# A change to a kernel

A Trainium2 kernel in Tile. Each change is traced through the code before it is run; then its result is given, and at the end why.

## The inputs

From the reference program:

~~~python
D_MODEL = 1024
BATCH = 1
SEQ = 512
DEPTH = 1
GRID_W = 64
CTX_LEN = 256
EPS = 1e-6
N_MOD = 6
GDN_HEADS = 8
GDN_DK = 128
GDN_DV = 128
GDN_CONV = 5
GDN_CHUNK = 64
DT_MIN = 0.001
DT_MAX = 0.1
GDN_QKV_W = GDN_HEADS * (2 * GDN_DK + GDN_DV)
MLA_HEADS = 8
MLA_Q_LORA = 384
MLA_KV_LORA = 256
MLA_NOPE = 128
MLA_ROPE = 64
MLA_V = 128
MLA_QK = MLA_NOPE + MLA_ROPE
Q_BLOCK = 128
ROPE_THETA = 10000.0
ROPE_AXIS = MLA_ROPE // 2
ROPE_FREQS = ROPE_AXIS // 2
D_FF = 4 * D_MODEL
N_BRANCH = 2
IN_SPLITS = (GDN_QKV_W, GDN_HEADS * GDN_DV, 2 * GDN_HEADS, 2 * GDN_HEADS,
             MLA_Q_LORA, MLA_KV_LORA, MLA_ROPE, N_BRANCH * D_MODEL)
IN_COLS = sum(IN_SPLITS)
kernel_name = 'hybrid_gdn_mla_dit_layer'
_drawn_inputs = setup_inputs
def setup_inputs(seed: int = 0) -> dict:
    key = jax.random.key(seed)
    ks = jax.random.split(key, 24)
    D = D_MODEL
    def nrm(k, shape, scale):
        return jax.random.normal(k, shape, jnp.float32) * scale
    def gain(k, n):
        return 1.0 + nrm(k, (DEPTH, n), 0.02)
    dt = jnp.exp(jax.random.uniform(ks[9], (DEPTH, 2, GDN_HEADS), jnp.float32,
                                    minval=math.log(DT_MIN), maxval=math.log(DT_MAX)))
    return {
        'x': nrm(ks[0], (BATCH, SEQ, D), 1.0),
        'c': nrm(ks[1], (BATCH, D), 1.0),
        'ctx': nrm(ks[2], (BATCH, CTX_LEN, D), 1.0),
        'c_ctx': nrm(ks[3], (D,), 1.0),
        'w_mod': nrm(ks[4], (DEPTH, D, N_MOD * D), D ** -0.5),
        'b_mod': nrm(ks[5], (DEPTH, N_MOD * D), 0.01),
        'norm_attn': gain(ks[6], D),
        'norm_mlp': gain(ks[7], D),
        'w_in': nrm(ks[8], (DEPTH, D, IN_COLS), D ** -0.5),
        'conv_qkv': nrm(ks[10], (DEPTH, GDN_CONV, GDN_QKV_W), GDN_CONV ** -0.5),
        'gdn_a_log': jnp.log(jax.random.uniform(ks[11], (DEPTH, 2, GDN_HEADS), jnp.float32, minval=1.0, maxval=16.0)),
        'gdn_dt_bias': dt + jnp.log(-jnp.expm1(-dt)),
        'gdn_out_norm': gain(ks[12], GDN_DV),
        'mla_q_a_norm': gain(ks[13], MLA_Q_LORA),
        'mla_kv_a_norm': gain(ks[14], MLA_KV_LORA),
        'w_uq': nrm(ks[15], (DEPTH, MLA_Q_LORA, MLA_HEADS * MLA_QK), MLA_Q_LORA ** -0.5),
        'w_ukv': nrm(ks[16], (DEPTH, MLA_KV_LORA, MLA_HEADS * (MLA_NOPE + MLA_V)), MLA_KV_LORA ** -0.5),
        'q_norm': gain(ks[17], MLA_QK),
        'k_norm': gain(ks[18], MLA_QK),
        'w_branch_gdn': nrm(ks[19], (DEPTH, GDN_HEADS * GDN_DV, D), (GDN_HEADS * GDN_DV) ** -0.5),
        'w_branch_mla': nrm(ks[20], (DEPTH, MLA_HEADS * MLA_V, D), (MLA_HEADS * MLA_V) ** -0.5),
        'w_out': nrm(ks[21], (DEPTH, D, D), D ** -0.5),
        'w_mlp_in': nrm(ks[22], (DEPTH, D, D_FF), D ** -0.5),
        'w_mlp_out': nrm(ks[23], (DEPTH, D_FF, D), 0.5 * D_FF ** -0.5),
    }
def setup_inputs(seed=0):
    import zlib
    import numpy as np
    out = dict(_drawn_inputs(seed))
    spreads = {}
    factors = {'b_mod': 4.212,
     'norm_attn': 7.325,
     'norm_mlp': 21.55,
     'gdn_out_norm': 24.088,
     'mla_q_a_norm': 8.0,
     'mla_kv_a_norm': 23.646,
     'q_norm': 8.0,
     'k_norm': 8.0}
    for name, (base, spread) in spreads.items():
        noise = np.random.default_rng([zlib.crc32(name.encode()), seed]).standard_normal(out[name].shape)
        drawn = base * np.exp(spread * noise) if base else spread * noise
        out[name] = jnp.asarray(drawn.astype(out[name].dtype))
    for name, factor in factors.items():
        out[name] = (out[name] * factor).astype(out[name].dtype)
    return out
~~~

## The kernel

This version passes the check below. Parts that the changes do not touch are left out, as marked.

~~~python
from contextlib import ExitStack
import concourse.bass as bass
import concourse.tile as tile
from concourse import mybir
from concourse._compat import with_exitstack
F32 = mybir.dt.float32
F32R = mybir.dt.float32r
AF = mybir.ActivationFunctionType
ALU = mybir.AluOpType
AX = mybir.AxisListType
PSUM = bass.MemoryType.PSUM
DRAM = bass.MemoryType.DRAM
P = 128
LOW = 1000000
AHEAD = 100
KT = 8
NL = 512
NC = 256
NT = NL + NC
H = 8
EPS = 1e-6
NE = 32
KEEP = 4
MASKS = {}
SMALL = (("cc", 16), ("b_mod", 48), ("n_attn", 8), ("n_mlp", 8), ("conv", 120), ("a_log", 16), ("dt_bias", 16),
         ("o_norm", 1), ("qa_norm", 3), ("kva_norm", 2))
ROWS = (("kn_row", 192), ("rope_c", 256), ("rope_s", 256))
EARLY = ("le", "ge", "gt", "lt", "ones") + tuple(n for n, _ in ROWS)
# ... lines 29 to 54 left out
    res = []
# ... lines 56 to 67 left out
def f32(ap):
    return ap.bitcast(F32)
@with_exitstack
def tile_layer(ctx, tc, I, out, stop=None, dbg=None):
# ... lines 72 to 76 left out
    def bc(ap, shape):
        return ap.to_broadcast(shape)
    cst = ctx.enter_context(tc.tile_pool(name="cst", bufs=1, reuse_waits="tile"))
    wp = ctx.enter_context(tc.tile_pool(name="wp", bufs=2, reuse_waits="tile", side="right"))
    ps = ctx.enter_context(tc.tile_pool(name="ps", bufs=1, reuse_waits="tile", space=PSUM))
    dr = ctx.enter_context(tc.tile_pool(name="dr", bufs=1, space=DRAM))
    banks = {"d": 2, "t": 1, "p": 2, "c": 2, "e": 1}
    def bank(tag):
        return ps.tile([P, 512], F32, tag=tag, name=tag, bufs=banks[tag])
    def v4(t):
        return t.rearrange("p (a b) -> p a b", b=128)
    hpool = tc.tile_pool(name="hp", bufs=1, reuse_waits="tile", side="right")
    hp = hpool.__enter__()
    hTh = hp.tile([P, KT, NL], F32R, name="hTh")
    hTl = hp.tile([P, KT, NL], F32R, name="hTl")
    cTh = hp.tile([P, KT, NC], F32R, name="cTh")
    cTl = hp.tile([P, KT, NC], F32R, name="cTl")
    stpool = tc.tile_pool(name="st", bufs=1, reuse_waits="tile")
    st = stpool.__enter__()
    xt = st.tile([P, KT, NL], F32, name="xt")
    ct = st.tile([P, KT, NC], F32, name="ct")
    epool = tc.tile_pool(name="ep", bufs=1, reuse_waits="tile", side="right")
    ep = epool.__enter__()
    mk = cst.tile([P, I["masks"].shape[1]], F32, name="mk")
    mk2 = ep.tile([P, I["early"].shape[1]], F32, name="mk2")
    def M(n):
        lo, hi = MASKS[n]
        return (mk2 if n in EARLY else mk)[:, lo:hi]
# ... lines 105 to 116 left out
    expt = cst.tile([P, 2, 16], F32, name="expt")
    pool.memset(expt[:, 0, :], -0.5)
    pool.memset(expt[:, 1, :], 0.5)
    onesf = cst.tile([P, P], F32, name="onesf")
    pool.memset(onesf, 1.0)
    def power(out_ap, in_ap, n, half):
        e = expt[:, 1 if half else 0, 0:n]
        pool.tensor_tensor(out_ap, in_ap, e, ALU.pow)
    convh = cst.tile([P, 24, 5], F32, name="convh")
    act.mul(convh, conv, 0.5)
    onh = cst.tile([P, 1], F32, name="onh")
    act.mul(onh, onorm, 0.5)
    def ahead():
        return tc.high_priority(offset=AHEAD)
    def low():
        return tc.high_priority(offset=-LOW)
    WN = 512
    def wchunk(src, nk=KT, n=P, eng=dve, keep=None):
        step = min(nk, WN // n)
        res = []
        for k in range(0, nk, step):
            wf = wp.tile([P, WN], F32, tag="wf", name="wf", bufs=4)[:, :step * n]
            if keep is None:
                wh = wp.tile([P, WN], F32R, tag="wh", name="wh", bufs=3)[:, :step * n]
                wl = wp.tile([P, WN], F32R, tag="wl", name="wl", bufs=3)[:, :step * n]
            else:
                wh = keep.tile([P, WN], F32R, tag="kh", name="kh", bufs=2 * KEEP)
                wl = keep.tile([P, WN], F32R, tag="kl", name="kl", bufs=2 * KEEP)
            nc.sync.dma_start(wf.rearrange("p (k n) -> p k n", k=step), src[:, k:k + step])
            act.copy(wh, wf)
            eng.tensor_tensor(wl, wf, f32(wh), ALU.subtract)
            res += [(wh[:, n * i:n * i + n], wl[:, n * i:n * i + n]) for i in range(step)]
        return res
    def mm3(po, lh, ll, rh, rl, first, last):
        pe.matmul(po, lh, rh, start=first, stop=False)
        pe.matmul(po, lh, rl, start=False, stop=False)
        pe.matmul(po, ll, rh, start=False, stop=last)
    def split_sb(full, hi, lo):
        act.copy(hi, full)
        dve.tensor_tensor(lo, full, f32(hi), ALU.subtract)
    sil = ep.tile([P, KT, 32], F32, name="sil")
    pool.memset(sil, 0.0)
    th = cst.tile([P, KT, 2], F32, name="th")
    act.activation(th, ccol, AF.Tanh, scale=0.5)
    chalf = cst.tile([P, KT, 2], F32, name="chalf")
    dve.tensor_scalar(chalf, ccol, 0.5, None, op0=ALU.mult)
    silc = cst.tile([P, KT, 2], F32, name="silc")
    dve.scalar_tensor_tensor(silc, th, 1.0, chalf, ALU.add, ALU.mult)
    act.copy(sil[:, :, 0:2], silc)
    mcol = cst.tile([P, 6, KT, 2], F32, name="mcol")
    def strips(po, ws, kt):
        for j, w in enumerate(ws):
            pe.matmul(po[32 * j:32 * j + 32, :], sil[:, kt, :], w, start=(kt == 0), stop=(kt == KT - 1),
                      skip_group_check=True)
    def gemv_step(q, acc, kt, ws):
        n = 1024 // len(ws)
        sc = silc[:, kt, 0:1]
        for i, w in enumerate(ws):
            c = slice(n * i, n * i + n)
            nc.sync.dma_start(w, I["w_mod"][q - 2, kt][:, c])
            if kt == 0:
                dve.tensor_scalar(acc[:, c], w, sc, None, op0=ALU.mult)
            else:
                dve.scalar_tensor_tensor(acc[:, c], w, sc, acc[:, c], ALU.mult, ALU.add)
    def gemv_end(q, acc, tag):
        pt = bank(tag)[:, 0:8]
        for j in range(8):
            pe.matmul(pt[:, j:j + 1], acc[:, 128 * j:128 * j + 128], onesf[:, 0:1], start=True, stop=True)
        dve.tensor_tensor(mcol[:, q, :, 0], pt, bmod[:, 8 * q:8 * q + 8], ALU.add)
    amod = cst.tile([P, KT, 2], F32, name="amod")
    amlp = cst.tile([P, KT, 1], F32, name="amlp")
    ghalf = cst.tile([P, KT, 1], F32, name="ghalf")
    d_cq = dr.tile([P, 3, NL], F32, name="d_cq")
    d_kv = dr.tile([P, 2, NT], F32, name="d_kv")
    d_kr = dr.tile([P, NT], F32, name="d_kr")
    d_z = dr.tile([8, P, NL], F32, name="d_z")
    d_y = dr.tile([P, 8, NL], F32, name="d_y")
    d_gate = dr.tile([16, P, NL], F32, name="d_gate")
    sskr = cst.tile([P, 6], F32, name="sskr")
    natpool = tc.tile_pool(name="nat", bufs=1, reuse_waits="tile", side="right")
    natw = natpool.__enter__()
    lg = natw.tile([P, 6, 32], F32, name="lg")
    kro = natw.tile([P, 6, 64], F32, name="kro")
    def hblk(b, kt):
        if b < 2:
            return cTh[:, kt, 128 * b:128 * b + 128], cTl[:, kt, 128 * b:128 * b + 128]
        b -= 2
        return hTh[:, kt, 128 * b:128 * b + 128], hTl[:, kt, 128 * b:128 * b + 128]
    order = (0, 4, 1, 5, 2, 6, 3, 7)
    def natural(pos, kts, ws):
        for kt, (w,) in zip(kts, ws):
            for b, po in pos:
                mm3(po, *hblk(b, kt), *w, kt == order[0], kt == order[-1])
    def spill(piece, b, po, tag):
        w = 256 if piece == 1 else 384
        src = po[:, 32:288] if piece == 1 else po
        ss = natw.tile([P, 2], F32, tag="nss", name="ss", bufs=2)
        junk = natw.tile([P, 384], F32, tag="njunk", name="junk")
        raw = natw.tile([P, 384], F32, tag="nraw", name="raw", bufs=4)
# ... lines 216 to 220 left out
        res = natw.tile([P, 3, P], F32, tag="nres", name="nres", bufs=2)
# ... lines 222 to 229 left out
    wmpool = tc.tile_pool(name="wm", bufs=8, reuse_waits="tile")
    wmp = wmpool.__enter__()
    def rms(t, n, r, tag):
        nb = n // P
        pss = bank(tag)
        sacc = st.tile([P, n], F32, tag=f"acc{r}", name="acc")
        act.activation(sacc, t[:, 0, :], AF.Square)
        for kt in range(1, KT):
            sq = st.tile([P, NL], F32, tag="sq", name="sq", bufs=2)[:, :n]
# ... lines 239 to 242 left out
        var = st.tile([P, 4], F32, tag="var", name="var", bufs=2)[:, :nb]
        rs = st.tile([P, 4], F32, tag="rs", name="rs", bufs=2)[:, :nb]
        dve.tensor_scalar(var, pss[:, 0:nb], 1.0 / 1024, EPS, op0=ALU.mult, op1=ALU.add)
        power(rs, var, nb, False)
        dg = st.tile([P, 4, P], F32, tag="dg", name="dg", bufs=2)[:, :nb, :]
        dve.tensor_tensor(dg, bc(ident.unsqueeze(1), [P, nb, P]), bc(rs.unsqueeze(2), [P, nb, P]), ALU.mult)
        po = bank(tag)[:, :n]
        for b in range(nb):
            pe.matmul(po[:, 128 * b:128 * b + 128], onesf, dg[:, b, :], start=True, stop=True)
        rb = st.tile([P, n], F32, tag=f"acc{r}", name="rb")
# ... lines 253 to 257 left out
    def modulation(qf):
        po = pm[:, 128 * qf:128 * qf + 128]
        for k2 in range(0, KT, 2):
            wm = wmp.tile([P, 2, 512], F32, tag="wm", name="wm")
# ... lines 262 to 264 left out
        rows = st.tile([P, P], F32, tag="rows", name="rows")
# ... lines 266 to 273 left out
    def modulate(kt, t, n, rb, hh, hl, r):
        u = st.tile([P, n], F32, tag=f"full{r}", name="full", bufs=2)
        sh = mcol[:, 0, kt, r:r + 1]
        dve.scalar_tensor_tensor(u, t[:, kt, :], amod[:, kt, r:r + 1], rb, ALU.mult, ALU.mult)
        act.activation(hh[:, kt, :], u, AF.Identity, bias=sh)
        dve.scalar_tensor_tensor(hl[:, kt, :], u, sh, f32(hh[:, kt, :]), ALU.add, ALU.subtract)
# ... lines 280 to 285 left out
        for kt in kts:
# ... lines 287 to 291 left out
        for kt in kts:
# ... lines 293 to 297 left out
    maskr = cst.tile([P, 2, P], F32R, name="maskr")
# ... lines 299 to 302 left out
    for (b, po) in pos1:
        act.copy(lg[:, b, :], po[:, 0:32])
        act.copy(kro[:, b, :], po[:, 288:352])
        junk = natw.tile([P, 384], F32, tag="njunk", name="junk")
        act.activation(junk[:, :64], po[:, 288:352], AF.Square, accum_out=sskr[:, b:b + 1])
        spill(1, b, po, "c")
    beta = cst.tile([P, 6, 2, 8], F32, name="beta")
    egc = cst.tile([P, 6, 2, 8], F32, name="egc")
    negc = cst.tile([P, 6, 2, 8], F32, name="negc")
    ekd = cst.tile([P, 6, 2, 8], F32, name="ekd")
    egl = cst.tile([P, 6, 2, 8], F32, name="egl")
    ghi = cst.tile([P, 6, 16], F32R, name="ghi")
    glo = cst.tile([P, 6, 16], F32R, name="glo")
    with tc.tile_pool(name="gt", bufs=1, reuse_waits="tile", side="right") as gt:
# ... lines 317 to 320 left out
        ea = gt.tile([P, 16], F32, name="ea")
        act.activation(ea, alog, AF.Exp)
        dx = gt.tile([P, 6, 16], F32, name="dx")
        dve.tensor_tensor(dx, lg[:, :, 16:32], bc(dtb.unsqueeze(1), [P, 6, 16]), ALU.add)
        ab = gt.tile([P, 6, 16], F32, name="ab")
        act.activation(ab, dx, AF.Abs)
        e = gt.tile([P, 6, 16], F32, name="e")
        act.activation(e, ab, AF.Exp, scale=-1.0)
        u = gt.tile([P, 6, 16], F32, name="u")
# ... lines 330 to 332 left out
        z = gt.tile([P, 6, 16], F32, name="z")
        dve.tensor_tensor(z, u, u, ALU.mult)
        ln = gt.tile([P, 6, 16], F32, name="ln")
# ... lines 336 to 340 left out
        g = gt.tile([P, 6, 16], F32, name="g")
# ... lines 342 to 352 left out
    for kt in order:
        natural(pos0, (kt,), [wchunk(I["w_nat"][:, kt:kt + 1, 0:384], 1, 384)])
    kw = natw.tile([P, 6, 64], F32, tag="njunk", name="kw")
    krd = natw.tile([P, 6, 2, 64], F32, tag="krd", name="krd")
# ... lines 357 to 360 left out
    krt = natw.tile([P, NT], F32, tag="krt", name="krt")
# ... lines 362 to 367 left out
    for b, po in pos0:
# ... lines 369 to 371 left out
    gpool = tc.tile_pool(name="gp", bufs=1, reuse_waits="tile")
    gp = gpool.__enter__()
    gxpool = tc.tile_pool(name="gx", bufs=1, reuse_waits="tile")
    gx = gxpool.__enter__()
    gypool = tc.tile_pool(name="gy", bufs=1, reuse_waits="tile")
    gy = gypool.__enter__()
    def project(chunk, with_ctx):
        pl = bank("d")
        pc = bank("d")[:, :NC] if with_ctx else None
        for k0 in (0, 4):
            for kt in range(k0, k0 + 4):
                mm3(pl, *chunk[kt], hTh[:, kt, :], hTl[:, kt, :], kt == 0, kt == KT - 1)
            if with_ctx:
                for kt in range(k0, k0 + 4):
                    mm3(pc, *chunk[kt], cTh[:, kt, :], cTl[:, kt, :], kt == 0, kt == KT - 1)
        return pl, pc
    GAP = 2
    NG = NT + GAP
    raw = gx.tile([P, NG + 2 * GAP], F32, name="raw")
# ... lines 391 to 393 left out
    def at(b):
        return 128 * b + (GAP if b >= 2 else 0)
    def convolve(pl, pc, ch, dst):
# ... lines 397 to 407 left out
        if pc is not None:
            pool.memset(raw[:, GAP + NC:GAP + NC + GAP], 0.0)
    def transposes(src, nb, tag):
        res = []
        b = 0
        while b < nb:
            n = min(4, nb - b)
            t = bank(tag)
            for q in range(n):
                c = at(b + q) if nb == 6 else 128 * (b + q)
                pe.transpose(t[:, 128 * q:128 * q + 128], src[:, c:c + 128], ident)
            res.append((t, b, n))
            b += n
        return res
    def gdn_in(pr):
        kT = gp.tile([P, 2, NG], F32, tag="kT", name="kT", bufs=2)
        qT = gp.tile([P, 2, NL], F32, tag="qT", name="qT", bufs=2)
        kn = gp.tile([P, 2, 6, P], F32, tag="kn", name="kn", bufs=2)
        vn = gp.tile([P, 2, 6, P], F32, tag="vn", name="vn", bufs=2)
        ssq = gp.tile([P, 2, 6], F32, tag="ssq", name="ssq", bufs=2)
        ssk = gp.tile([P, 2, 6], F32, tag="ssk", name="ssk", bufs=2)
        nk = gp.tile([P, 2, 6], F32, tag="nk", name="nk", bufs=2)
        r2 = gp.tile([P, 2, 6], F32, tag="r2", name="r2", bufs=2)
        junk = gx.tile([P, P], F32, tag="junk", name="junk")
# ... lines 432 to 442 left out
        res = (kT, qT, kn, vn, ssq, ssk, nk, r2)
        for h in range(2):
            hd = 2 * pr + h
            vT = gx.tile([P, NG], F32, tag="vT", name="vT")
# ... lines 447 to 462 left out
    Sx = gy.tile([P, 3, 4, 4, 32], F32, name="Sx")
    for g in range(3):
        pool.memset(Sx[:, g], 0.0)
    V2 = [gy.tile([P, 4, P], F32, name=f"V{i}") for i in range(2)]
    for t in V2:
        pool.memset(t, 0.0)
    off = gy.tile([P, 12, P], F32, name="off")
    for c0 in range(0, 12, 4):
        pool.memset(off[:, c0:c0 + 4, :], 0.0)
    def flat(t):
        return t.rearrange("p a b -> p (a b)")
    def gdn_gram(pr, ops):
        kT, qT, kn, vn, ssq, ssk, nk, r2 = ops
        h0 = 2 * pr
        br2 = gp.tile([P, 6, 2, 2], F32, tag="br2", name="br2", bufs=2)
        bkd = gp.tile([P, 6, 2, 2], F32, tag="bkd", name="bkd", bufs=2)
        sA = gx.tile([P, 6, 2, 2], F32, tag="sA", name="sA")
# ... lines 480 to 484 left out
        A = gp.tile([P, 12, P], F32, tag="A", name="A", bufs=2)
        QK = gp.tile([P, 8, P], F32, tag="QK", name="QK", bufs=2)
        for b2 in range(3):
            pg = bank("e")
            for bb in range(2):
                b = 2 * b2 + bb
                rr = []
                for d in range(2):
                    for src in (ghi, glo):
                        t = gx.tile([P, 2, P], F32R, tag=f"rh{len(rr)}", name="rh")
# ... lines 495 to 502 left out
            if b2 == 0:
                gam = gx.tile([P, 4, P], F32, tag="Bt", name="gam", bufs=2)
# ... lines 505 to 507 left out
            Bt = gx.tile([P, 4, P], F32, tag="Bt", name="Bt", bufs=2)
# ... lines 509 to 520 left out
        dA = dr.tile([12, 2, P, 32], F32, tag="dA", name="dA", bufs=2)
        Dc, DT = (gx.tile([P, 4, P], F32, tag="Bt", name="Da", bufs=2).rearrange("p a b -> p (a b)")[:, 0:384]
# ... lines 523 to 529 left out
    def gdn_prep(pr, ops, gram):
        kT, qT, kn, vn, ssq, ssk, nk, r2 = ops
        A, QK, br2, bkd, dA = gram
        dB = dr.tile([12, 2, P, 32], F32, tag="dB", name="dB", bufs=2)
        dC = dr.tile([P, 768], F32, tag="dC", name="dC", bufs=2)
        pt = gy.tile([96, 32, 32], F32, tag="pt", name="pt")
        act.dma_start(flat(pt), dA.rearrange("c q (d a) b -> (c q d) (a b)", d=4))
        def neighbours(n, fill):
            for d in range(P // n):
                q = slice(n * d, n * d + n)
                e = slice(n * (d ^ 1), n * (d ^ 1) + n)
                if fill:
                    pool.tensor_copy(off[q, :, e], A[q, :, e])
                else:
                    pool.memset(off[q, :, e], 0.0)
        neighbours(64, False)
        neighbours(32, True)
        for k in range(NE - 2, 0, -1):
            w = NE - 1 - k
            tu = gy.tile([96, 384], F32, tag="tu", name="tu")
# ... lines 550 to 553 left out
        Dc = gy.tile([P, 12, 32], F32, tag="Dc", name="D1")
        D2 = gy.tile([P, 12, 32], F32, tag="DT", name="D2")
# ... lines 556 to 560 left out
        Q = gy.tile([P, 1024], F32, tag="pt", name="Q")
# ... lines 562 to 572 left out
        E = A
        T2 = gy.tile([P, 12, 32], F32, tag="tu", name="T2")
        dve.transpose(flat(T2), flat(D2))
        dve.tensor_tensor(Dc, Dc, bc(M("up").unsqueeze(1), [P, 12, 32]), ALU.mult)
        dve.tensor_tensor(T2, T2, bc(M("lo").unsqueeze(1), [P, 12, 32]), ALU.mult)
        dve.tensor_tensor(Dc, Dc, T2, ALU.add)
        DT = gy.tile([P, 12, 32], F32, tag="DT", name="DT")
# ... lines 580 to 582 left out
        R = gy.tile([P, 12, 32], F32, tag="tu", name="R")
        S2 = gy.tile([P, 12, 2, 32], F32, tag="S2", name="S2")
        R2 = gy.tile([P, 12, 2, 32], F32, tag="R2", name="R2")
        def expand(eng, t, src):
            eng.tensor_tensor(t, bc(src.unsqueeze(2), [P, 12, 2, 32]),
                              bc(M("s2").rearrange("p (e b) -> p e b", e=2).unsqueeze(1), [P, 12, 2, 32]), ALU.mult)
# ... lines 589 to 599 left out
        G = Qk[:, :, 0]
        U = Q[:, 768:960].rearrange("p (g e b) -> p g e b", g=3, e=2)
        dve.transpose(U, Qk[:, :, 1, :, 0, :])
        for r, src, m in ((1, G[:, :, :, 1, :], "up"), (0, U, "li")):
# ... lines 604 to 611 left out
        W = gy.tile([P, 3, 4, 32], F32, tag="tu", name="W")
# ... lines 613 to 628 left out
        def wide():
            return [bank("p")[:, 0:64 * n].rearrange("p (c b) -> p c b", c=n) for n in (8, 4)]
# ... lines 631 to 643 left out
        for i, cs in enumerate((slice(0, 8), slice(8, 12))):
# ... lines 645 to 647 left out
    def gdn_chain(pr, ops, prep):
# ... lines 649 to 651 left out
        ob = gp.tile([P, 2, 4, P], F32, tag="ob", name="ob")
        S_ = [None, None]
        order = ([0, 1, 2, 3, 4, 5], [1, 0, 5, 4, 3, 2])
        seen = set()
        def tri(src, d, tag):
            t = gp.tile([P, 2, P], F32, tag=tag, name=tag, bufs=2)
            sgn = 1 if d == 0 else -1
            pool.affine_select(t, src, pattern=[[0, 2], [sgn, P]], compare_op=ALU.is_ge, fill=0.0, base=0,
                               channel_multiplier=-sgn)
            return t
        def two(tag):
            return gp.tile([P, 2, P], F32, tag=tag, name=tag, bufs=2)
        def pair_bank(tag="c"):
            return bank(tag).rearrange("p (s h n) -> p s h n", s=2, h=2)
        D = range(2)
        HH = range(2)
# ... lines 668 to 744 left out
    def gdn_out(pr, res):
        ob, ssq = res
        h0 = 2 * pr
        so = gp.tile([P, 2, 4], F32, tag="so", name="so")
        junk = gp.tile([P, 2, P], F32, tag="y", name="y", bufs=2)[:, 0, :]
        rq = gp.tile([P, 2, 4], F32, tag="rq", name="rq")
        f = gp.tile([P, 2, 4], F32, tag="f", name="f")
# ... lines 752 to 761 left out
        for h in range(2):
# ... lines 763 to 766 left out
            tz = gp.tile([P, NL], F32, tag="sz", name="sz")
# ... lines 768 to 770 left out
    def gate_chunk(i):
        pz, _ = project(wchunk(I["w_gate"][i]), False)
        tz = gy.tile([P, NL], F32, tag="tanh", name="tg")
        act.activation(tz, pz, AF.Tanh, scale=0.5)
        nc.sync.dma_start(d_gate[i], tz)
    def z_chunk(hd):
        pz, _ = project(wchunk(I["w_z"][hd]), False)
        tz = gy.tile([P, NL], F32, tag="tanh", name="tz")
        act.activation(tz, pz, AF.Tanh, scale=0.5)
        dve.scalar_tensor_tensor(tz, tz, 1.0, pz, ALU.add, ALU.mult)
        nc.sync.dma_start(d_z[hd], tz)
# ... lines 782 to 784 left out
    def fill(pr):
        for kind, i in fills[pr]:
            if kind == "z":
                z_chunk(i)
            else:
                gate_chunk(i)
# ... lines 791 to 811 left out
    lpool = tc.tile_pool(name="lp", bufs=1, reuse_waits="tile", side="right")
    lp = lpool.__enter__()
    rows = lp.tile([P, 896], F32, name="rows")
# ... lines 815 to 819 left out
    cqh = lp.tile([P, 3, NL], F32R, name="cqh")
    cql = lp.tile([P, 3, NL], F32R, name="cql")
    ckh = lp.tile([P, 2, NT], F32R, name="ckh")
    ckl = lp.tile([P, 2, NT], F32R, name="ckl")
    mrpool = tc.tile_pool(name="mr", bufs=1, reuse_waits="tile", side="right")
    mr = mrpool.__enter__()
    krx = lp.tile([P, NT], F32R, name="krx")
    for src, th_, tl_, nk, w in ((d_cq, cqh, cql, 3, 128), (d_kv, ckh, ckl, 2, 256)):
        for c0 in range(0, src.shape[2], w):
            c = slice(c0, c0 + w)
            raw = wp.tile([P, WN], F32, tag="wf", name="raw", bufs=4)[:, :nk * w]
# ... lines 831 to 833 left out
    raw = mr.tile([P, NT], F32, tag="raw", name="raw")
# ... lines 835 to 837 left out
    ym = [gp.tile([P, 2, NL], F32, tag=t, name="ym", bufs=2) for t in ("qT", "qT", "QK", "QK")]
    mpool = tc.tile_pool(name="mp", bufs=1, reuse_waits="tile")
    mp = mpool.__enter__()
    def split_ps(src, hi, lo):
        act.copy(hi, src)
        dve.tensor_tensor(lo, src, f32(hi), ALU.subtract)
    turn = [0]
    def pbank(pr):
        turn[0] += 1
        return bank("tece"[turn[0] % 4] if pr else "tdd"[turn[0] % 3])
    def queries(pr):
        uk = wchunk(I["w_uq"][pr], 3, 384)
        qn = mr.tile([P, 1536], F32, tag="qn", name="qn").rearrange("p (a h n) -> p a h n", a=4, h=2)
        ssq = mr.tile([P, 4, 2], F32, tag="ssq", name="ssq")
        junk = mr.tile([P, 256], F32, tag="rsw", name="junk")
# ... lines 853 to 861 left out
        sc = mp.tile([P, 4, 2], F32, tag="sc", name="sc", bufs=2)
        dve.tensor_scalar(ssq, ssq, 1.0, 192 * EPS, op0=ALU.mult, op1=ALU.add)
        power(sc.rearrange("p a b -> p (a b)"), ssq.rearrange("p a b -> p (a b)"), 8, False)
        qr = mr.tile([P, 1024], F32, tag="qr", name="qr").rearrange("p (h a b c) -> p h a b c", h=2, a=4, b=2)
        for h in range(2):
            rope(nc, mr, qr[:, h, :, 0, :], qn[:, :, h, 128:192], ropec, ropes)
            act.copy(qr[:, h, :, 1, :], qr[:, h, :, 0, :])
        return qn, qr, sc
    def operands(pr, h, qs, late=False):
        qn, qr, sc = qs
        uk = wchunk(I["w_ukv"][2 * pr + h], 2, 256)
        kn = mr.tile([P, 6, P], F32, tag="kn", name="kn", bufs=2)
        v2 = gp.tile([P, 2, 6, P], F32R, tag="A", name="v2", bufs=2)
        ssk = mr.tile([P, 6], F32, tag="ssk", name="ssk", bufs=2)
        rk = mr.tile([P, 6], F32, tag="rk", name="rk", bufs=2)
        junk = mr.tile([P, 128], F32, tag="junk", name="junk2")
        for b2 in range(3):
            po = pbank(pr or late).rearrange("p (a n) -> p a n", a=2)
            for bb in range(2):
                c = slice(256 * b2 + 128 * bb, 256 * b2 + 128 * bb + 128)
                for k in range(2):
                    mm3(po[:, bb], ckh[:, k, c], ckl[:, k, c], *uk[k], k == 0, k == 1)
            bs = slice(2 * b2, 2 * b2 + 2)
            for bb in range(2):
                act.activation(junk, po[:, bb, 0:128], AF.Square, accum_out=ssk[:, 2 * b2 + bb:2 * b2 + bb + 1])
# ... lines 887 to 889 left out
        dve.tensor_scalar(ssk, ssk, 1.0 / 192, EPS, op0=ALU.mult, op1=ALU.add)
        power(rk, ssk, 6, False)
        qh = mp.tile([P, NL], F32R, tag="qh", name="qh", bufs=2)
        ql = mp.tile([P, NL], F32R, tag="ql", name="ql", bufs=2)
        qrh = mp.tile([P, NL], F32R, tag="qrh", name="qrh", bufs=2)
        qrl = mp.tile([P, NL], F32R, tag="qrl", name="qrl", bufs=2)
# ... lines 896 to 901 left out
        rkt = mr.tile([6, P], F32, tag="rkt", name="rkt", bufs=2)
        act.copy(rkt, t)
        d_rk = dr.tile([6, P], F32, tag="d_rk", name="d_rk", bufs=2)
        act.dma_start(d_rk, rkt)
        rkb = mp.tile([P, NT], F32, tag="rkb", name="rkb", bufs=2)
        nc.sync.dma_start(rkb, bc(d_rk.rearrange("b p -> (b p)").unsqueeze(0), [P, NT]))
        t = pbank(pr or late)
        for b in range(4):
            pe.transpose(t[:, 128 * b:128 * b + 128], qr[:, h, b].rearrange("p a b -> p (a b)"), ident)
        split_ps(t, qrh, qrl)
        kh = mp.tile([P, NT], F32R, tag="kh", name="kh", bufs=2)
        kl = mp.tile([P, NT], F32R, tag="kl", name="kl", bufs=2)
        for b0, n in ((0, 4), (4, 2)):
            c = slice(128 * b0, 128 * (b0 + n))
            t = pbank(pr or late)[:, :128 * n]
            for b in range(n):
                pe.transpose(t[:, 128 * b:128 * b + 128], kn[:, b0 + b, :], ident)
            split_ps(t, kh[:, c], kl[:, c])
        return qh, ql, qrh, qrl, kh, kl, rkb, v2[:, 0], v2[:, 1], sc
    def attention(pr, h, ops):
        qh, ql, qrh, qrl, kh, kl, rkb, vh, vl, sc = ops
        for q2 in range(2):
            pth = gp.tile([P, 2 * NG], F32R, tag="kT", name="pth", bufs=2)[:, 0:1536]
            pth = pth.rearrange("p (a b) -> p a b", a=6)
            ptl = gp.tile([P, 6, 256], F32R, tag="kn", name="ptl", bufs=2)
            for qq in range(2):
                qb = 2 * q2 + qq
                c = slice(128 * qb, 128 * qb + 128)
                mx = mp.tile([P, 4], F32, tag="mx", name="mx", bufs=3)
                pr_ = gp.tile([P, 2, NT], F32, tag="vn", name="pp", bufs=2)
                sx = pr_[:, 1, :]
                pr_ = pr_[:, 0, :]
                for kk in range(2):
                    s = bank("d")[:, :384]
                    ks = slice(384 * kk, 384 * kk + 384)
                    mm3(s, qh[:, c], ql[:, c], kh[:, ks], kl[:, ks], True, False)
                    pe.matmul(s, qrh[:, c], krx[:, ks], start=False, stop=False)
                    pe.matmul(s, qrl[:, c], krx[:, ks], start=False, stop=True)
                    dve.tensor_tensor_reduce(sx[:, ks], s, rkb[:, ks], 1.0, mx[:, 0:1] if kk else -3.0e38,
                                             ALU.mult, ALU.max, accum_out=mx[:, kk:kk + 1])
                dve.scalar_tensor_tensor(mx[:, 3:4], mx[:, 1:2], -1.0, sc[:, qb, h:h + 1], ALU.mult, ALU.mult)
                sm = mp.tile([P, 4], F32, tag="sm", name="sm", bufs=3)
# ... lines 944 to 953 left out
            for b in range(6):
                mm3(po, vh[:, b, :], vl[:, b, :], pth[:, b, :], ptl[:, b, :], b == 0, b == 5)
            act.copy(ym[pr][:, h, 256 * q2:256 * q2 + 256], po)
    qs = queries(0)
    o0 = operands(0, 0, qs)
    o1 = operands(0, 1, qs, True)
    attention(0, 0, o0)
    gdn_out(3, res3)
# ... lines 962 to 986 left out
    ygpool = tc.tile_pool(name="yg", bufs=1, reuse_waits="tile", side="right")
    yg = ygpool.__enter__()
    ytpool = tc.tile_pool(name="yt", bufs=1, reuse_waits="tile", side="right")
    ytp = ytpool.__enter__()
    ygh = yg.tile([P, H, NL], F32R, tag="ygh", name="ygh")
    ygl = yg.tile([P, H, NL], F32R, tag="ygl", name="ygl")
    yt = ytp.tile([P, KT, NL], F32, name="yt")
    mgpool = tc.tile_pool(name="mg1", bufs=1, reuse_waits="tile", side="right")
    mg1 = mgpool.__enter__()
    ymh = mg1.tile([P, H, NL], F32R, tag="ymh", name="ymh")
    yml = mg1.tile([P, H, NL], F32R, tag="yml", name="yml")
    alt = (pool, dve)
    for h in range(H):
        nc.sync.dma_start(yt[:, h, :], d_y[:, h, :])
        split_sb(yt[:, h, :], ygh[:, h, :], ygl[:, h, :])
    for ot in range(KT):
        nc.sync.dma_start(yt[:, ot, :], d_gate[ot])
        w = wchunk(I["w_bg"][ot], eng=alt[ot % 2])
        po = bank("d")
        for kt in range(KT):
            mm3(po, *w[kt], ygh[:, kt, :], ygl[:, kt, :], kt == 0, kt == KT - 1)
        dve.scalar_tensor_tensor(yt[:, ot, :], yt[:, ot, :], 1.0, po, ALU.add, ALU.mult)
    for h in range(H):
        split_sb(ym[h // 2][:, h % 2, :], ymh[:, h, :], yml[:, h, :])
    gpool.__exit__(None, None, None)
    x1pool = tc.tile_pool(name="x1p", bufs=1, reuse_waits="tile")
    x1p = x1pool.__enter__()
    x1 = x1p.tile([P, KT, NL], F32, name="x1")
    wk = x1p
    nc.sync.dma_start(x1, I["xT"])
    yspool = tc.tile_pool(name="ysp", bufs=1, reuse_waits="tile")
    ysp = yspool.__enter__()
    ysh = ysp.tile([P, KT, NL], F32R, name="ysh")
    ysl = ysp.tile([P, KT, NL], F32R, name="ysl")
    mgp = tc.tile_pool(name="mg", bufs=1, reuse_waits="tile")
    mg = mgp.__enter__()
    def gacc(p):
        return p.tile([P, 1024], F32, tag="ga", name="ga")
    def kept():
        return [wk.tile([P, WN], F32, tag=t, name="wm", bufs=2 * KEEP) for t in ("kh", "kl")]
    for ot in range(KT):
        gt_ = mg.tile([P, NL], F32, tag="gt", name="gt", bufs=2)
        nc.sync.dma_start(gt_, d_gate[8 + ot])
        w = wchunk(I["w_bm"][ot], eng=alt[ot % 2])
        po = bank("d")
        for kt in range(KT):
            mm3(po, *w[kt], ymh[:, kt, :], yml[:, kt, :], kt == 0, kt == KT - 1)
        dve.scalar_tensor_tensor(gt_, gt_, 1.0, po, ALU.add, ALU.mult)
        dve.tensor_tensor(gt_, gt_, yt[:, ot, :], ALU.add)
        split_sb(gt_, ysh[:, ot, :], ysl[:, ot, :])
        if ot < 4:
            if ot == 0:
                ga = gacc(mg)
            for kt in range(2 * ot, 2 * ot + 2):
                gemv_step(2, ga, kt, kept())
        elif ot == 5:
            gemv_end(2, ga, "c")
            ga = gacc(mg)
        if ot > 5:
            for kt in range(2 * ot - 12, 2 * ot - 10):
                gemv_step(3, ga, kt, kept())
    dve.tensor_scalar(ghalf, mcol[:, 2, :, 0:1], 0.5, None, op0=ALU.mult)
    acc = mg.tile([P, NL], F32, name="acc")
    h2h = yg.tile([P, KT, NL], F32R, tag="ygh", name="h2h")
    h2l = yg.tile([P, KT, NL], F32R, tag="ygl", name="h2l")
    wms = [mg1.tile([P, 4, 1024], F32, tag=t, name="wms") for t in ("ymh", "yml")]
    halves = (slice(0, NC), slice(NC, NL))
    def product(w, rh, rl, c):
        po = bank("d")[:, 0:c.stop - c.start]
        for kt in range(KT):
            mm3(po, *w[kt], rh[:, kt, c], rl[:, kt, c], kt == 0, kt == KT - 1)
        return po
    def residual(ot, w, c):
        po = product(w, ysh, ysl, c)
        dve.scalar_tensor_tensor(x1[:, ot, c], po, ghalf[:, ot, :], x1[:, ot, c], ALU.mult, ALU.add)
        if ot == 0:
            act.activation(acc[:, c], x1[:, ot, c], AF.Square)
        else:
            sq = mg.tile([P, NL], F32, tag="gt", name="sq", bufs=2)[:, c]
            act.activation(sq, x1[:, ot, c], AF.Square)
            dve.tensor_tensor(acc[:, c], acc[:, c], sq, ALU.add)
    def statistics(i, c):
        pss = bank("c")
        for b in range(2):
            s = c.start + 128 * b
            pe.matmul(pss[:, b:b + 1], acc[:, s:s + 128], onesf[:, 0:1], start=True, stop=True)
        var = mg.tile([P, 2], F32, tag="var", name="var", bufs=2)
        rs = mg.tile([P, 2], F32, tag="rs", name="rs", bufs=2)
        dve.tensor_scalar(var, pss[:, 0:2], 1.0 / 1024, EPS, op0=ALU.mult, op1=ALU.add)
        power(rs, var, 2, False)
        dg = mg.tile([P, 2, P], F32, tag="dg", name="dg", bufs=2)
        dve.tensor_tensor(dg, bc(ident.unsqueeze(1), [P, 2, P]), bc(rs.unsqueeze(2), [P, 2, P]), ALU.mult)
        rb = bank("te"[i])[:, 0:NC]
        for b in range(2):
            pe.matmul(rb[:, 128 * b:128 * b + 128], onesf, dg[:, b, :], start=True, stop=True)
        return rb
    def modulated(c, rb):
        for kt in range(KT):
            u = mg.tile([P, NC], F32, tag="u", name="u", bufs=3)
            sh = mcol[:, 3, kt, 0:1]
            dve.scalar_tensor_tensor(u, x1[:, kt, c], amlp[:, kt, :], rb, ALU.mult, ALU.mult)
            act.activation(h2h[:, kt, c], u, AF.Identity, bias=sh)
            dve.scalar_tensor_tensor(h2l[:, kt, c], u, sh, f32(h2h[:, kt, c]), ALU.add, ALU.subtract)
    full = slice(0, NL)
    for ot in range(KT - KEEP):
        residual(ot, wchunk(I["w_out"][ot], eng=alt[ot % 2]), full)
        if ot == 0:
            for kt in range(4, 8):
                gemv_step(3, ga, kt, [wms[0][:, kt - 4, :]])
        elif ot == 1:
            gemv_end(3, ga, "c")
            ga = gacc(mg)
            for kt in range(4):
                gemv_step(4, ga, kt, [wms[1][:, kt, :]])
        elif ot == 2:
            for kt in range(4, 8):
                gemv_step(4, ga, kt, [wms[0][:, kt - 4, :]])
    gemv_end(4, ga, "c")
    dve.scalar_tensor_tensor(amlp, mcol[:, 4, :, 0:1], 1.0, nmlp.unsqueeze(2), ALU.add, ALU.mult)
    ws = [wchunk(I["w_out"][ot], keep=wk) for ot in range(KT - KEEP, KT)]
    rbs = []
    for i, c in enumerate(halves):
        for ot, w in zip(range(KT - KEEP, KT), ws):
            residual(ot, w, c)
        rbs.append(statistics(i, c))
    for c, rb in zip(halves, rbs):
        modulated(c, rb)
    mgp.__exit__(None, None, None)
# ... lines 1115 to 1117 left out
    with tc.tile_pool(name="ml", bufs=1, reuse_waits="tile") as ml:
        def squared_relu(po, r, a_, hi, lo):
            act.activation(r, po, AF.Relu)
            act.activation(hi, r, AF.Square)
            pool.tensor_tensor(a_, r, r, ALU.mult)
            dve.tensor_tensor(lo, a_, f32(hi), ALU.subtract)
        for qt in range(4):
            ah, al = [], []
            if qt == 0:
                ws = [wchunk(I["w_mi"][f], keep=wk) for f in range(KEEP)]
                for f in range(KEEP):
                    ah.append(ml.tile([P, NL], F32R, tag="ah", name="ah", bufs=16))
                    al.append(ml.tile([P, NL], F32R, tag="al", name="al", bufs=16))
                for c, tags in zip(halves, ("ddpp", "cctd")):
                    pos = [bank(t)[:, 0:NC] for t in tags]
                    for kt in range(KT):
                        for po, w in zip(pos, ws):
                            mm3(po, *w[kt], h2h[:, kt, c], h2l[:, kt, c], kt == 0, kt == KT - 1)
                    for f, po in enumerate(pos):
                        r = ml.tile([P, NL], F32, tag="r", name="r", bufs=2)
                        a_ = ml.tile([P, NL], F32, tag="a", name="a", bufs=2)
                        squared_relu(po, r[:, c], a_[:, c], ah[f][:, c], al[f][:, c])
            for f in range(len(ah), 8):
                w = wchunk(I["w_mi"][8 * qt + f], eng=pool if qt == 0 and f < KEEP + 2 else dve)
                po = product(w, h2h, h2l, full)
                r = ml.tile([P, NL], F32, tag="r", name="r", bufs=2)
                a_ = ml.tile([P, NL], F32, tag="a", name="a", bufs=2)
                ah.append(ml.tile([P, NL], F32R, tag="ah", name="ah", bufs=16))
                al.append(ml.tile([P, NL], F32R, tag="al", name="al", bufs=16))
                squared_relu(po, r, a_, ah[f], al[f])
                if qt == 0:
                    if f == KEEP:
                        ga = gacc(ml)
                    for kt in range(2 * (f - KEEP), 2 * (f - KEEP) + 2):
                        gemv_step(5, ga, kt, kept())
            for ot in range(KT):
                w = wchunk(I["w_mo"][ot, qt])
                po = bank("d")
                for kt in range(KT):
                    mm3(po, *w[kt], ah[kt], al[kt], kt == 0, kt == KT - 1)
                if qt == 0 and ot == 0:
                    gemv_end(5, ga, "c")
                dve.scalar_tensor_tensor(x1[:, ot, :], po, mcol[:, 5, ot, 0:1], x1[:, ot, :], ALU.mult, ALU.add)
                if qt == 3 and out is not None:
                    act.dma_start(out[:, ot, :], x1[:, ot, :])
    ygpool.__exit__(None, None, None)
    x1pool.__exit__(None, None, None)
def rope(nc, tp, dst, src, c, s):
    dve = nc.vector
    sw = tp.tile([P, 4, 64], F32, tag="rsw", name="rsw")
    s4 = src.rearrange("p b (a h f) -> p b a h f", a=2, h=2)
    w4 = sw.rearrange("p b (a h f) -> p b a h f", a=2, h=2)
    n4 = s.rearrange("p b (a h f) -> p b a h f", a=2, h=2)
    for h in range(2):
        dve.tensor_tensor(w4[:, :, :, h, :], s4[:, :, :, 1 - h, :], n4[:, :, :, h, :], ALU.mult)
    dve.tensor_tensor(dst, src, c, ALU.mult)
    dve.tensor_tensor(dst, dst, sw, ALU.add)
def layout(inputs):
    import numpy as np
    c_ = np.ascontiguousarray
    g = {k: np.asarray(v) for k, v in inputs.items()}
    def col(a):
        return c_(a.reshape(-1, P).T)
    def chunks(w):
        k, n = w.shape
        return c_(w.reshape(k // P, P, n // P, P).transpose(2, 1, 0, 3))
    def kpn(w):
        k, n = w.shape
        return w.reshape(k // P, P, n).transpose(1, 0, 2)
    def rep(a):
        return c_(np.broadcast_to(a.reshape(1, -1), (P, a.size)))
    w_in = g["w_in"][0]
    A = {}
    A["xT"] = c_(kpn(g["x"][0].T))
    A["cxT"] = c_(kpn(g["ctx"][0].T))
    wm = g["w_mod"][0].reshape(KT, P, 6, 1024)
    A["w_mod0"] = c_(wm[:, :, 0:2].reshape(4, 2, P, 2, 2, 4, P).transpose(5, 0, 2, 1, 3, 4, 6).reshape(4, 4, P, 2, 512))
    A["w_mod"] = c_(wm[:, :, 2:].transpose(2, 0, 1, 3))
    A["w_qkv"] = chunks(w_in[:, :3072])
    A["w_z"] = chunks(w_in[:, 3072:4096])
    A["w_nat"] = c_(kpn(np.concatenate([w_in[:, 4128:4512], w_in[:, 4096:4128], w_in[:, 4512:4832]], 1)))
    A["w_gate"] = chunks(w_in[:, 4832:])
    A["w_uq"] = c_(g["w_uq"][0].reshape(3, P, 4, 384).transpose(2, 1, 0, 3))
    A["w_ukv"] = c_(g["w_ukv"][0].reshape(2, P, 8, 256).transpose(2, 1, 0, 3))
    A["w_bg"] = chunks(g["w_branch_gdn"][0])
    A["w_bm"] = chunks(g["w_branch_mla"][0])
    A["w_out"] = chunks(g["w_out"][0])
    A["w_mi"] = chunks(g["w_mlp_in"][0])
    A["w_mo"] = c_(chunks(g["w_mlp_out"][0]).reshape(8, P, 4, 8, P).transpose(0, 2, 1, 3, 4))
    t = np.arange(NL)
    inv = np.power(np.float32(10000.0), -np.arange(16, dtype=np.float32) / np.float32(16)).astype(np.float32)
    ac = []
    as_ = []
    for pos in (t // 64, t % 64):
        ang = pos.astype(np.float32)[:, None] * inv
        cs, sn = np.cos(ang), np.sin(ang)
        ac += [cs, cs]
        as_ += [-sn, sn]
    small = {"cc": np.stack([g["c"][0].reshape(KT, P), g["c_ctx"].reshape(KT, P)], -1).transpose(1, 0, 2),
# ... lines 1217 to 1225 left out
    for n, a in small.items():
        lo, hi = MASKS[n]
        A["early" if n in EARLY else "masks"][:, lo:hi] = a.reshape(P, hi - lo)
    A["rows"] = c_(np.concatenate([rep(g["q_norm"][0]), small["kn_row"], small["rope_c"].reshape(P, 256),
                                   small["rope_s"].reshape(P, 256)], 1))
    return A
def kernel(**inputs):
# ... lines 1233 to 1236 left out
    from concourse.bass_utils import run_bass_kernel_spmd as _run
    nc = _bacc.Bacc("TRN2", target_bir_lowering=False, num_devices=1)
    arrays, aps = {}, {}
    for name, a in layout(inputs).items():
        arrays[f"in_{name}"] = a
        aps[name] = nc.dram_tensor(f"in_{name}", a.shape, _mybir.dt.from_np(a.dtype), kind="ExternalInput").ap()
    out = nc.dram_tensor("out_0", (P, KT, NL), F32, kind="ExternalOutput").ap()
    with _tile.TileContext(nc, schedule_with_timeline_sim=True) as tc:
        tile_layer(tc, aps, out)
    r = _run(nc, [arrays], core_ids=[0])
# ... lines 1247 to 1249 left out
~~~

## The check

Each version is built for the chip and then run in the instruction-level simulator with its race detector on. The run must end, and the outputs must be finite and agree with the reference within bounds. A version can fail by a data race, a semaphore race, a deadlock, NaN or inf, wrong values, a read of memory that it has not written, or a refusal by the build. The simulator fills memory that was never written with NaN and refuses most reads of bytes that still belong to an earlier tile. Tile gives a tile its slot at its first write; tiles of one tag take their slots in the order in which the code first writes them, while other ready work may be reordered; a deadlock over slots is found when the kernel is built.

## Change 1, to the kernel above

~~~diff
--- before.py
+++ after.py
@@ -1121,45 +1121,136 @@
             act.activation(hi, r, AF.Square)
             pool.tensor_tensor(a_, r, r, ALU.mult)
             dve.tensor_tensor(lo, a_, f32(hi), ALU.subtract)
-        for qt in range(4):
-            ah, al = [], []
-            if qt == 0:
-                ws = [wchunk(I["w_mi"][f], keep=wk) for f in range(KEEP)]
-                for f in range(KEEP):
-                    ah.append(ml.tile([P, NL], F32R, tag="ah", name="ah", bufs=16))
-                    al.append(ml.tile([P, NL], F32R, tag="al", name="al", bufs=16))
-                for c, tags in zip(halves, ("ddpp", "cctd")):
-                    pos = [bank(t)[:, 0:NC] for t in tags]
-                    for kt in range(KT):
-                        for po, w in zip(pos, ws):
-                            mm3(po, *w[kt], h2h[:, kt, c], h2l[:, kt, c], kt == 0, kt == KT - 1)
-                    for f, po in enumerate(pos):
-                        r = ml.tile([P, NL], F32, tag="r", name="r", bufs=2)
-                        a_ = ml.tile([P, NL], F32, tag="a", name="a", bufs=2)
-                        squared_relu(po, r[:, c], a_[:, c], ah[f][:, c], al[f][:, c])
-            for f in range(len(ah), 8):
-                w = wchunk(I["w_mi"][8 * qt + f], eng=pool if qt == 0 and f < KEEP + 2 else dve)
-                po = product(w, h2h, h2l, full)
+        HK = KT // 2
+        c0, c1 = halves
+        TB = {i: [ml.tile([P, HK, NC], F32R, name=f"tb{i}{q}") for q in range(2)] for i in (2, 3, 4)}
+        def quarters(kt):
+            f1, f2 = (ml.tile([P, NL], F32, tag=t, name="hf", bufs=2) for t in "ra")
+            pool.tensor_tensor(f1, f32(h2h[:, kt, :]), f32(h2l[:, kt, :]), ALU.add)
+            pool.tensor_tensor(f2, f32(h2h[:, HK + kt, :]), f32(h2l[:, HK + kt, :]), ALU.add)
+            tb = [ml.tile([P, NC], F32, tag="tb", name="tb", bufs=4) for _ in range(4)]
+            dve.tensor_tensor(tb[0], f1[:, c1], f1[:, c0], ALU.subtract)
+            dve.tensor_tensor(tb[1], f2[:, c1], tb[0], ALU.subtract)
+            dve.tensor_tensor(tb[2], f2[:, c1], f1[:, c1], ALU.subtract)
+            dve.tensor_tensor(tb[3], f2[:, c0], tb[1], ALU.subtract)
+            split_sb(tb[0], h2h[:, kt, c1], h2l[:, kt, c1])
+            for i in (2, 3, 4):
+                split_sb(tb[i - 1], TB[i][0][:, kt, :], TB[i][1][:, kt, :])
+        def amounts():
+            return [ml.tile([P, NL], F32R, tag=t, name=t, bufs=14) for t in ("ah", "al")]
+        def pair(f, res):
+            w = []
+            for src in (I["w_mi"][f], I["w_mi"][f + 1]):
+                for j in range(2):
+                    t = wp.tile([P, WN], F32, tag="wf", name="wa", bufs=4)
+                    nc.sync.dma_start(t.rearrange("p (k n) -> p k n", k=HK), src[:, HK * j:HK * j + HK])
+                    w.append(t)
+            a11, a12, a21, a22 = w
+            X, Y, V, Z = (bank(t)[:, 0:NC] for t in "pcte")
+            def combine(x, y, op):
+                t = ml.tile([P, WN], F32, tag="ws", name="ws", bufs=4)
+                pool.tensor_tensor(t, x, y, op)
+                return t
+            def mult(po, a, rhs, first):
+                hi = wk.tile([P, WN], F32R, tag="kh", name="kh", bufs=2 * KEEP)
+                lo = wk.tile([P, WN], F32R, tag="kl", name="kl", bufs=2 * KEEP)
+                split_sb(a, hi, lo)
+                for kt in range(HK):
+                    n = slice(128 * kt, 128 * kt + 128)
+                    rh, rl = rhs(kt)
+                    for i, (l_, r_) in enumerate(((hi, rh), (hi, rl), (lo, rh))):
+                        pe.matmul(po, l_[:, n], r_, start=first and kt == 0 and i == 0,
+                                  stop=kt == HK - 1 and i == 2, skip_group_check=True)
+            def quarter(i, c):
+                return lambda kt: (h2h[:, HK * i + kt, c], h2l[:, HK * i + kt, c])
+            def combined(i):
+                return lambda kt: (TB[i][0][:, kt, :], TB[i][1][:, kt, :])
+            def part(po):
+                t = ml.tile([P, NC], F32, tag="tb", name="part", bufs=4)
+                act.copy(t, po)
+                return t
+            cs = [ml.tile([P, NL], F32, tag="r", name="cs", bufs=2) for _ in range(2)]
+            mult(X, a11, quarter(0, c0), True)
+            p1 = part(X)
+            s1 = combine(a21, a22, ALU.add)
+            mult(V, a12, quarter(1, c0), True)
+            dve.tensor_tensor(cs[0][:, c0], V, p1, ALU.add)
+            s2 = combine(s1, a11, ALU.subtract)
+            mult(Y, s1, quarter(0, c1), True)
+            p5 = part(Y)
+            yield
+            s4 = combine(a12, s2, ALU.subtract)
+            mult(X, s2, combined(2), False)
+            u2 = part(X)
+            s3 = combine(a11, a21, ALU.subtract)
+            mult(Z, a22, combined(4), True)
+            mult(Y, s4, quarter(1, c1), False)
+            dve.tensor_tensor(cs[0][:, c1], Y, u2, ALU.add)
+            yield
+            mult(X, s3, combined(3), False)
+            u3 = part(X)
+            dve.tensor_tensor(cs[1][:, c0], Z, u3, ALU.add)
+            dve.tensor_tensor(cs[1][:, c1], p5, u3, ALU.add)
+            for c_ in cs:
+                a_ = ml.tile([P, NL], F32, tag="a", name="a", bufs=2)
+                hi, lo = amounts()
+                squared_relu(c_, c_, a_, hi, lo)
+                res.append((hi, lo))
+            yield
+        a_q = [amounts() for _ in range(KEEP)]
+        ws = [wchunk(I["w_mi"][f], keep=wk) for f in range(KEEP)]
+        for c, tags in zip(halves, ("ddpp", "cctd")):
+            pos = [bank(t)[:, 0:NC] for t in tags]
+            for kt in range(KT):
+                for po, w in zip(pos, ws):
+                    mm3(po, *w[kt], h2h[:, kt, c], h2l[:, kt, c], kt == 0, kt == KT - 1)
+            for f, po in enumerate(pos):
                 r = ml.tile([P, NL], F32, tag="r", name="r", bufs=2)
                 a_ = ml.tile([P, NL], F32, tag="a", name="a", bufs=2)
-                ah.append(ml.tile([P, NL], F32R, tag="ah", name="ah", bufs=16))
-                al.append(ml.tile([P, NL], F32R, tag="al", name="al", bufs=16))
-                squared_relu(po, r, a_, ah[f], al[f])
-                if qt == 0:
-                    if f == KEEP:
-                        ga = gacc(ml)
-                    for kt in range(2 * (f - KEEP), 2 * (f - KEEP) + 2):
-                        gemv_step(5, ga, kt, kept())
-            for ot in range(KT):
-                w = wchunk(I["w_mo"][ot, qt])
-                po = bank("d")
-                for kt in range(KT):
-                    mm3(po, *w[kt], ah[kt], al[kt], kt == 0, kt == KT - 1)
-                if qt == 0 and ot == 0:
-                    gemv_end(5, ga, "c")
-                dve.scalar_tensor_tensor(x1[:, ot, :], po, mcol[:, 5, ot, 0:1], x1[:, ot, :], ALU.mult, ALU.add)
-                if qt == 3 and out is not None:
-                    act.dma_start(out[:, ot, :], x1[:, ot, :])
+                squared_relu(po, r[:, c], a_[:, c], a_q[f][0][:, c], a_q[f][1][:, c])
+        ga = TB[4][0].bitcast(F32).rearrange("p a b -> p (a b)")
+        for f in range(KEEP, 8):
+            w = wchunk(I["w_mi"][f], eng=pool if f < KEEP + 2 else dve)
+            po = product(w, h2h, h2l, full)
+            r = ml.tile([P, NL], F32, tag="r", name="r", bufs=2)
+            a_ = ml.tile([P, NL], F32, tag="a", name="a", bufs=2)
+            a_q.append(amounts())
+            squared_relu(po, r, a_, *a_q[f])
+            for kt in range(2 * (f - KEEP), 2 * (f - KEEP) + 2):
+                gemv_step(5, ga, kt, kept())
+        def second(qt, ot):
+            w = wchunk(I["w_mo"][ot, qt])
+            po = bank("d")
+            for kt in range(KT):
+                mm3(po, *w[kt], *a_q[kt], kt == 0, kt == KT - 1)
+            if qt == 0 and ot == 0:
+                gemv_end(5, ga, "c")
+            dve.scalar_tensor_tensor(x1[:, ot, :], po, mcol[:, 5, ot, 0:1], x1[:, ot, :], ALU.mult, ALU.add)
+            if qt == 3 and out is not None:
+                act.dma_start(out[:, ot, :], x1[:, ot, :])
+        for qt in range(4):
+            ot = 0
+            if qt == 0:
+                while ot < HK:
+                    second(0, ot)
+                    quarters(ot)
+                    ot += 1
+            res = []
+            if qt < 3:
+                todo = [pair(8 * qt + 8 + f, res) for f in range(0, 8, 2)]
+                while todo:
+                    n = 1 if ot < 8 else 2
+                    for _ in range(3):
+                        for p_ in todo[:n]:
+                            next(p_)
+                        if _ < 2 and ot < 8:
+                            second(qt, ot)
+                            ot += 1
+                    todo = todo[n:]
+            while ot < 8:
+                second(qt, ot)
+                ot += 1
+            a_q = res
     ygpool.__exit__(None, None, None)
     x1pool.__exit__(None, None, None)
 def rope(nc, tp, dst, src, c, s):
~~~

### Trace

1. The diff, in order.
 - The `qt` loop over `w_mi`/`w_mo` goes. `c0, c1`, `HK = 4` and six F32R tiles `TB[2..4]`, `[128,4,256]`, arrive in `ml`.
 - `quarters(kt)` uses tags `r`, `a`, `tb` (4) and rewrites `h2h`/`h2l` in `c1`.
 - `amounts()` uses `ah`/`al` with 14 slots instead of 16.
 - `pair(f, res)` is a generator with four `wf` loads, banks p, c, t, e, and tags `ws` (4), `kh`/`kl` (8), `tb`, `r` (2), `a`.
 - The first eight blocks stay ordinary. `ga` is now a view of `TB[4][0]`.
 - `second(qt, ot)` holds the old second product. A driver interleaves `pair` and `second`.

2. Algebra. `tb[0]` = B12−B11 = T1, `tb[1]` = B22−T1 = T2, `tb[2]` = B22−B12 = T3, `tb[3]` = B21−T2. Weights: s1 = a21+a22, s2 = s1−a11, s3 = a11−a21, s4 = a12−s2. X holds P1, then P1+P6, then +P7. Y holds P5, then +s4·B22. The outputs are V+p1, Y+u2, Z+u3, p5+u3. These are the seven Winograd products, with the sign of T4 turned to match `Z` being added. The algebra closes.

3. Does accumulating after `stop` lose bits? `mult(X, s2, combined(2), False)` issues no `start` on X. The Trainium skill's PSUM page says bits stay set until the next `first_mm` over that bank and quadrant, and that a synchronised read in the middle of a group is allowed. X has its own bank, so nothing else clears it. `act.copy(t, po)` only reads. Closed.

4. Does `ga` meet `TB[4]` too early? `gemv_step(5, ga, kt, kept())` writes kt 0..7 for f = 4..7, with `kt == 0` initialising all 1024 columns. `gemv_end(5, ga, "c")` is in `second(0, 0)`, traced before `quarters(0)`, whose `split_sb` first writes T4 there. Tile orders that write after read. `gacc(ml)` is no longer needed. Closed.

5. Does `quarters` spoil data still in use? For kt=0 it reads both halves 0 and 4, then replaces `h2h[:, 0, c1]` with T1. All ordinary `w_mi` products are traced earlier, and later users want `quarter(0, c1)` = T1 and `quarter(1, c1)` = B22, which is untouched. The last trip, kt=3, pairs with 7. Closed. The Pool operations here and in `combine` touch SBUF only, so no PSUM rule is met.

6. Space. `ml` is 24 (TB) + 56 (ah, al) + 8 (r, a) + 4 (tb) + 8 (ws) = 100 KiB. With x1p 48, wp 20 and yg 32 that is 200 KiB, 204800 bytes, if the left-out lines 1115 to 1117 close the other pools. Against about 208 KiB, 8192 bytes remain for `cst`. Its printed tiles other than `mk` sum to 5600 bytes, leaving 2592 for `mk`, whose width is in left-out `_masks` lines. The printed names account for at least 238 small columns and 128 for `ident`. The total cannot be completed; no finding.

7. Does `amounts` fit 14 slots? At qt=1, eight are held by `a_q`. Pairs 0, 1, 2 take six, and pair 3 takes its two after `second(1, 7)` has been traced. That is 8+6 = 14, then releases. Closed.

8. Driver by hand, qt=0: the opening loop leaves `ot` = 4. Pair 0 runs with n=1, and `if _ < 2 and ot < 8` brings `ot` to 6. Pair 1 brings it to 8. Then `n = 1 if ot < 8 else 2` gives 2, so pairs 2 and 3 run as a1, b1, a2, b2, a3, b3. At qt=1 and 2, `ot` goes 0, 2, 4, 6, 8, so n=1 throughout.

9. With n=1, can `second` block the pair? Stage 1 loads four `wa` tiles into `wf`, which has four slots. The two `wf` tiles of `second` wait until stage 2 frees some. Stage 2 uses `ws`, `kh`, `kl`, `tb` and banks, none of which `second` first writes in those tags. So stage 2 is ready work and may move ahead. Closed.

10. With n=2, which reads release the four `wa` of pair a (pair 2)? a11: `s3 = combine(a11, a21, ALU.subtract)`, stage 2. a12: `s4 = combine(a12, s2, ALU.subtract)`, stage 2. a21: the same `s3`. a22: `mult(Z, a22, combined(4), True)`, stage 2. So none of the four slots is free at the end of a1. b1 then wants four more `wf` slots for pair 3, in `nc.sync.dma_start(t.rearrange(...), ...)`.

11. Can a2 run ahead of b1 to free one? Order of first writes in `ws`: s1_a, s2_a, s1_b, s2_b, s4_a, s3_a. Three of four slots are free, but s4_a must follow s1_b, and s1_b is `combine(a21, a22, ALU.add)` on pair b's third and fourth loads. So a12, a11 and a21 of pair a stay held.

12. The remaining way out is a22_a. Its `split_sb(a, hi, lo)` needs a `kh` tile. Order in `kh`: a11_a, a12_a, s1_a, a11_b, a12_b, s1_b, s2_a, a22_a, s4_a. So the copy for a22_a must follow the copy for a11_b, which reads b's first load. That load needs a `wf` slot. The ring is complete: b's first `wf` load waits for any of a's four; three wait on `ws` order behind b's loads, and the fourth on `kh` order behind b's first load. Spare slots in `ws` and `kh` do not help, because order, not count, holds them.

13. Do the other tags with n=2 matter? Z_b waits in tag e for stage a3, whose X product and `tb` part are independent of Z_b. `r`: cs0_a, cs0_b, cs1_a, with cs0_a freed by its own `squared_relu`. `tb`: p5_a and p5_b are held, with two left. These would resolve; the fault is in `wf` alone.

14. Weighing. Values, aliasing, PSUM bits and the other tags close. Space is tight and partly unseen, so a refusal for size stays possible. The ring in steps 10 to 12 follows on every schedule that keeps first-write order within a tag, at qt=0 with pairs 2 and 3. The forecast is a slot deadlock found when the kernel is built.

Verdict before the run: it deadlocks (chance of passing: 17 in 100).

### Result

The version deadlocked.

~~~text
DeadlockException: Deadlock detected!
Tile wa_12237 (needed by I-12238, InstDMACopy from kernel.py::1146) is waiting for a slot of tag 'wf' of pool 'wp' (bufs=4); all of that tag's slots are held by wa_12166, wa_12168, wa_12170, wa_12172.
If the tiles on a line above must be live at the same time, raise bufs= for their tag or give some of them another tag.
  line 1335, in kernel: with _tile.TileContext(nc, schedule_with_timeline_sim=True) as tc:
~~~

## Trying a fix

Steps 10 to 12 found this fault. `wa_12237` is pair 3's first load; `wa_12166`, `wa_12168`, `wa_12170` and `wa_12172` are pair 2's four, filling `wf` (bufs=4). `n = 1 if ot < 8 else 2` set it off. Pair 2's stage 2 must be traced before pair 3's loads.

~~~diff
--- before.py
+++ after.py
@@ -1240,5 +1240,5 @@
                 todo = [pair(8 * qt + 8 + f, res) for f in range(0, 8, 2)]
                 while todo:
-                    n = 1 if ot < 8 else 2
+                    n = 1
                     for _ in range(3):
                         for p_ in todo[:n]:
~~~

With `n = 1`, pair 2 writes its last `ws` and `kh` tiles before pair 3 writes any, so its `wf` slots drain. `r` sees two `cs` tiles per pair, and `ah` reaches 8+6 = 14 before `second(1, 7)` releases eight. Tile may still start pair 3 early as slots free, and no memory is added. The deadlock may have hidden a refusal for space or wrong values from the seven products; both look less likely than a pass. Chance of passing: 77 in 100.

The patched version was refused by the build.

~~~text
DOES NOT COMPILE: [INTERNAL_ERROR] [NCC_INLA001] Unhandled exception with message: === BIR verification failed ===
Reason: Instruction output is consumed by FP32r matmult I-11829 but is not rounded to FP32r
Instruction: I-11272
Opcode: TensorScalarPtr
Instruction Source: (TensorScalarPtr: I-11272)Source Kernel "kernel:"File "kernel.py",line 178
Output index: 0
Argument AP:
Access Pattern: [[1024,128],[1,512]]
Offset: 0
Memory Location: {tb40_10918}@SB<0,89888>(128x4096)#Internal DebugInfo: <tb40_10918||[128, 4, 256]>
[cut]
~~~

### A second try, on top of the first

The run shows the deadlock gone; another fault that it hid now shows. The message, cut at its end, says that I-11272 writes `tb40_10918` unrounded while FP32r matmul I-11829 consumes it. Line 178 is `gemv_step`'s `dve.tensor_scalar(acc[:, c], w, sc, ...)` at `kt == 0`. Change 1's `ga = TB[4][0].bitcast(F32)...` makes `acc` a view of the F32R tile that `combined(4)` feeds to `mult(Z, a22, ...)`. The access pattern's 1024 columns match. Step 4 proved only the order; the build goes by the tile, whatever is rewritten before the matmul. The `scalar_tensor_tensor` writes beside it have the same slip. `ga` needs an F32 tile of its own in the same 4096 bytes: one tag, as `kept()` shares `kh` with F32R tiles. A separate `gacc(ml)` would cost 4 KiB.

~~~diff
--- before.py
+++ after.py
@@ -1124,5 +1124,4 @@
         HK = KT // 2
         c0, c1 = halves
-        TB = {i: [ml.tile([P, HK, NC], F32R, name=f"tb{i}{q}") for q in range(2)] for i in (2, 3, 4)}
         def quarters(kt):
             f1, f2 = (ml.tile([P, NL], F32, tag=t, name="hf", bufs=2) for t in "ra")
@@ -1209,5 +1208,7 @@
                 a_ = ml.tile([P, NL], F32, tag="a", name="a", bufs=2)
                 squared_relu(po, r[:, c], a_[:, c], a_q[f][0][:, c], a_q[f][1][:, c])
-        ga = TB[4][0].bitcast(F32).rearrange("p a b -> p (a b)")
+        ga = ml.tile([P, 1024], F32, tag="tb40", name="ga")
+        TB = {i: [ml.tile([P, HK, NC], F32R, tag=f"tb{i}{q}", name=f"tb{i}{q}") for q in range(2)]
+              for i in (2, 3, 4)}
         for f in range(KEEP, 8):
             w = wchunk(I["w_mi"][f], eng=pool if f < KEEP + 2 else dve)
~~~

All writes of the new `TB[4][0]` come from `split_sb` with an F32R output, and `ga` feeds only F32 matmuls. `TB` is made after `ga` but before `quarters` or `pair` runs. The slot passes on once `gemv_end(5, ga, "c")` has read it, before `quarters(0)`. Both tiles are 4096 bytes, so space is unchanged. Values and races are still unseen: the seven products and accumulation after a read remain the risk. Chance of passing: 82 in 100.

The patched version passed the check.

The run confirms that `n = 1` and a separate F32 `ga` together pass; it was not run on a chip. The patch cures both faults for the check. For the second fault the use of the bytes stays the same: `ga` is summed in F32, read by F32 matmuls, and then the slot is rewritten by `split_sb`. Only the tile to which the build attributes the early writes differs, so that edit satisfies the build's test and is not shown to remove a wrong value. It gives up the interleaving of pairs 2 and 3 in the code's order; the seven products stay. One reading is wrong: in "The access pattern's 1024 columns match", 1024 is the row step, and the access covers 512 columns, as `n = 1024 // len(ws)` gives with two tiles.

## Why change 1 failed

Two rules decide. The first is the stated one for slots: tiles of one tag are first written in code order. A generator that stops at a `yield` with its last reads of a full tag still ahead can be put behind another generator's loads. It deadlocks when those reads also need tiles of `ws` or `kh` whose turn comes after tiles that the waiting loads must feed. Before the change no such generator existed: `wchunk` traced the copy and the subtraction of each `wf` tile right after its load. With `n = 1` a pair's three stages are always traced before the next pair's loads.

The second comes from the build's message: an arithmetic write, such as `tensor_scalar`, to a tile that an FP32r matmul reads has to round to FP32r. The message names the early `gemv_step` write, although `split_sb` rewrites those bytes before the matmul, so order in time does not satisfy the rule. Before the change `gacc(ml)` gave `ga` an F32 tile of its own. Two tiles of one tag may differ in dtype, as the tiles of `kh` already did; now the `tb40` slot holds first an F32 tile and then an F32R one.

On a chip. The build stops while the instructions are being ordered, so no program exists and nothing reaches a chip.

The trace in hindsight. Steps 8 and 10 to 12 decided the first fault. Step 4 settled only the order between `ga` and `TB[4]`; it did not ask which dtype writes a tile that an FP32r matmul reads, and its remark that `gacc(ml)` is no longer needed passed over the F32 tile that this call supplied, so its "Closed" was false. Step 14 repeats the error where it says that aliasing closes. The recounts agree: 100 KiB in `ml`, 200 KiB printed in all, 238 small columns, and 8+6 = 14 for `ah`. Step 6 rested on left-out lines; the patched version takes the same bytes in `ml` and was built, so the doubt about space is settled. The algebra of step 2 and the accumulation after `stop` in step 3 stand unchanged in the patched version.

To carry over. When generators that share a pool tag are interleaved, write out the first-write order of every shared tag across a `yield`, and check that enough last reads of a full tag can run without the next generator's loads to free slots for all of those loads that the remaining last reads wait behind. A read that merely stands later in the code may move ahead, as in step 9; it cannot when it needs a tile whose turn in a shared tag comes after a tile fed by those loads, even if that tag has free slots. When a tile is reused through a bitcast view, check the dtype of each write against the matmuls that read the tile, as well as their order.
